# Row-broadcast of the cumulative gate in the gated-delta preparation: from a masked-product matmul to TensorE transposes of the finished sums, with the Pool step and its semaphores removed

A Trainium2 kernel in raw Bass, reviewed for correctness before it was run.

## The reference

~~~python
import jax, jax.numpy as jnp
from jax import lax
import numpy as np
D_MODEL = 1024
BATCH = 1
SEQ = 128
DEPTH = 1
DEC_BATCH = 1
DEC_SEQ = 512
PAST_LEN = 128
GRID_W = 64
CONV_WIDTH = D_MODEL // 2
DN_HEADS = 4
DN_DK = (D_MODEL // 2) // DN_HEADS
DN_DV = (D_MODEL // 2) // DN_HEADS
DN_KEY = DN_HEADS * DN_DK
DN_VAL = DN_HEADS * DN_DV
CHUNK = 64
D_FF = 2816
N_MOD = 9
EPS = 1e-6
PROJ_DIM = 3 * CONV_WIDTH + 2 * DN_KEY + 2 * DN_VAL + 4 * DN_HEADS
SPLITS = [CONV_WIDTH, 2 * CONV_WIDTH, 3 * CONV_WIDTH,
          3 * CONV_WIDTH + 2 * DN_KEY + DN_VAL,
          3 * CONV_WIDTH + 2 * DN_KEY + 2 * DN_VAL]
kernel_name = "hybrid_conv_gdn_macaron_diffusion_step"
def _rmsnorm(x, g):
    xf = x.astype(jnp.float32)
    y = xf * lax.rsqrt(jnp.mean(xf * xf, axis=-1, keepdims=True) + EPS)
    return (y * g.astype(jnp.float32)).astype(x.dtype)
def _l2norm(x):
    return x * lax.rsqrt(jnp.sum(x * x, axis=-1, keepdims=True) + EPS)
def _conv3(x, w):
    zeros = jnp.zeros_like(x[:, :1])
    prev = jnp.concatenate([zeros, x[:, :-1]], axis=1)
    nxt = jnp.concatenate([x[:, 1:], zeros], axis=1)
    return prev * w[0] + x * w[1] + nxt * w[2]
def _swiglu(h, w_in, w_out):
    a, b = jnp.split(h @ w_in, 2, axis=-1)
    return (jax.nn.silu(a) * b) @ w_out
def _gated_delta(q, k, v, beta, g, s0):
    B, L, H, DK = q.shape
    n = L // CHUNK
    to_c = lambda t: t.reshape(B, n, CHUNK, H, -1).transpose(1, 0, 3, 2, 4)
    to_s = lambda t: t.reshape(B, n, CHUNK, H).transpose(1, 0, 3, 2)
    qc, kc, vc = to_c(q * (DK ** -0.5)), to_c(k), to_c(v)
    bc = to_s(beta)
    gc = jnp.cumsum(to_s(g), axis=-1)
    tril = jnp.tril(jnp.ones((CHUNK, CHUNK), bool))
    strict = jnp.tril(jnp.ones((CHUNK, CHUNK), bool), -1)
    diff = gc[..., :, None] - gc[..., None, :]
    decay = jnp.where(tril, jnp.exp(jnp.where(tril, diff, 0.0)), 0.0)
    kb = kc * bc[..., None]
    lmat = jnp.where(strict, jnp.einsum('nbhcd,nbhed->nbhce', kb, kc) * decay, 0.0)
    eye = jnp.eye(CHUNK, dtype=jnp.float32)
    tmat = lax.linalg.triangular_solve(eye + lmat, jnp.broadcast_to(eye, lmat.shape),
                                       left_side=True, lower=True, unit_diagonal=True)
    u = tmat @ (vc * bc[..., None])
    wk = tmat @ (kb * jnp.exp(gc)[..., None])
    qk = jnp.where(tril, jnp.einsum('nbhcd,nbhed->nbhce', qc, kc) * decay, 0.0)
    qg = qc * jnp.exp(gc)[..., None]
    kg = kc * jnp.exp(gc[..., -1:] - gc)[..., None]
    g_last = jnp.exp(gc[..., -1])
    def step(s, inp):
        qg_i, kg_i, u_i, w_i, qk_i, gl_i = inp
        v_new = u_i - w_i @ s
        o = qg_i @ s + qk_i @ v_new
        s = s * gl_i[..., None, None] + jnp.einsum('bhcd,bhce->bhde', kg_i, v_new)
        return s, o
    s_fin, o = lax.scan(step, s0, (qg, kg, u, wk, qk, g_last))
    o = o.transpose(1, 0, 3, 2, 4).reshape(B, L, H, -1)
    return o, s_fin
def _mixer(h, w_in, conv_w, dn_conv_w, a_log, dt_bias, dn_norm, w_out, s0_fwd, s0_bwd, on_grid):
    B, L, _ = h.shape
    f32 = jnp.float32
    proj = h @ w_in
    cb, cc, ch, qkv, z, ab = jnp.split(proj, SPLITS, axis=-1)
    u = cc * ch
    if on_grid:
        rows = L // GRID_W
        u = _conv3(u.reshape(B, rows, GRID_W, CONV_WIDTH), conv_w).reshape(B, L, CONV_WIDTH)
    else:
        u = _conv3(u, conv_w)
    y_conv = cb * u
    qkv = jax.nn.silu(_conv3(qkv, dn_conv_w))
    q, k, v = jnp.split(qkv, [DN_KEY, 2 * DN_KEY], axis=-1)
    q = _l2norm(q.astype(f32).reshape(B, L, DN_HEADS, DN_DK))
    k = _l2norm(k.astype(f32).reshape(B, L, DN_HEADS, DN_DK))
    v = v.astype(f32).reshape(B, L, DN_HEADS, DN_DV)
    ab = ab.astype(f32).reshape(B, L, 4, DN_HEADS)
    A = jnp.exp(a_log.astype(f32))
    dtb = dt_bias.astype(f32)
    g_f = -A[0] * jax.nn.softplus(ab[:, :, 0] + dtb[0])
    beta_f = jax.nn.sigmoid(ab[:, :, 1])
    g_b = -A[1] * jax.nn.softplus(ab[:, :, 2] + dtb[1])
    beta_b = jax.nn.sigmoid(ab[:, :, 3])
    o_f, s_f = _gated_delta(q, k, v, beta_f, g_f, s0_fwd.astype(f32))
    rev = lambda t: t[:, ::-1]
    o_b, s_b = _gated_delta(rev(q), rev(k), rev(v), rev(beta_b), rev(g_b), s0_bwd.astype(f32))
    o = o_f + rev(o_b)
    o = _rmsnorm(o, dn_norm) * jax.nn.silu(z.astype(f32)).reshape(B, L, DN_HEADS, DN_DV)
    y_dn = o.reshape(B, L, DN_VAL).astype(h.dtype)
    out = jnp.concatenate([y_conv, y_dn], axis=-1) @ w_out
    return out, s_f.astype(h.dtype), s_b.astype(h.dtype)
def _layer(x, mod, s0_fwd, s0_bwd, on_grid, norm_ffn1, w_ffn1_in, w_ffn1_out, norm_mix, w_mix_in, conv_w,
           dn_conv_w, dn_a_log, dn_dt_bias, dn_norm, w_mix_out, norm_ffn2, w_ffn2_in, w_ffn2_out):
    sh1, sc1, gt1, sh2, sc2, gt2, sh3, sc3, gt3 = jnp.split(mod, N_MOD, axis=-1)
    h = _rmsnorm(x, norm_ffn1) * (1 + sc1) + sh1
    x = x + 0.5 * gt1 * _swiglu(h, w_ffn1_in, w_ffn1_out)
    h = _rmsnorm(x, norm_mix) * (1 + sc2) + sh2
    m, s_f, s_b = _mixer(h, w_mix_in, conv_w, dn_conv_w, dn_a_log, dn_dt_bias, dn_norm, w_mix_out,
                         s0_fwd, s0_bwd, on_grid)
    x = x + gt2 * m
    h = _rmsnorm(x, norm_ffn2) * (1 + sc3) + sh3
    x = x + 0.5 * gt3 * _swiglu(h, w_ffn2_in, w_ffn2_out)
    return x, s_f, s_b
def setup_inputs(seed: int = 0) -> dict:
    key = jax.random.key(seed)
    ks = jax.random.split(key, 24)
    nrm = lambda k, shape, s: jax.random.normal(k, shape, jnp.float32) * s
    gain = lambda k, shape: 1.0 + 0.02 * jax.random.normal(k, shape, jnp.float32)
    dt = jnp.exp(jax.random.uniform(ks[15], (DEPTH, 2, DN_HEADS), jnp.float32,
                                    np.log(1e-3), np.log(1e-1)))
    return {
        "x_prompt": nrm(ks[0], (BATCH, SEQ, D_MODEL), 1.0),
        "x_sample": nrm(ks[1], (DEC_BATCH, DEC_SEQ, D_MODEL), 1.0),
        "state_dn_fwd": nrm(ks[2], (DEC_BATCH, DEPTH, DN_HEADS, DN_DK, DN_DV), 1.0),
        "state_dn_bwd": nrm(ks[3], (DEC_BATCH, DEPTH, DN_HEADS, DN_DK, DN_DV), 1.0),
        "c": nrm(ks[4], (DEC_BATCH, D_MODEL), 1.0),
        "c_ctx": nrm(ks[5], (D_MODEL,), 1.0),
        "w_ada": nrm(ks[6], (DEPTH, D_MODEL, N_MOD * D_MODEL), 0.5 * D_MODEL ** -0.5),
        "b_ada": nrm(ks[7], (DEPTH, N_MOD * D_MODEL), 0.02),
        "norm_ffn1": gain(ks[8], (DEPTH, D_MODEL)),
        "w_ffn1_in": nrm(ks[9], (DEPTH, D_MODEL, 2 * D_FF), D_MODEL ** -0.5),
        "w_ffn1_out": nrm(ks[10], (DEPTH, D_FF, D_MODEL), D_FF ** -0.5),
        "norm_mix": gain(ks[11], (DEPTH, D_MODEL)),
        "w_mix_in": nrm(ks[12], (DEPTH, D_MODEL, PROJ_DIM), D_MODEL ** -0.5),
        "conv_w": nrm(ks[13], (DEPTH, 3, CONV_WIDTH), 3 ** -0.5),
        "dn_conv_w": nrm(ks[14], (DEPTH, 3, 2 * DN_KEY + DN_VAL), 3 ** -0.5),
        "dn_a_log": jnp.log(jax.random.uniform(ks[16], (DEPTH, 2, DN_HEADS), jnp.float32, 1.0, 16.0)),
        "dn_dt_bias": dt + jnp.log(-jnp.expm1(-dt)),
        "dn_norm": gain(ks[17], (DEPTH, DN_DV)),
        "w_mix_out": nrm(ks[18], (DEPTH, CONV_WIDTH + DN_VAL, D_MODEL), (CONV_WIDTH + DN_VAL) ** -0.5),
        "norm_ffn2": gain(ks[19], (DEPTH, D_MODEL)),
        "w_ffn2_in": nrm(ks[20], (DEPTH, D_MODEL, 2 * D_FF), D_MODEL ** -0.5),
        "w_ffn2_out": nrm(ks[21], (DEPTH, D_FF, D_MODEL), D_FF ** -0.5),
        "norm_final": gain(ks[22], (D_MODEL,)),
    }
def reference(x_prompt, x_sample, state_dn_fwd, state_dn_bwd, c, c_ctx, w_ada, b_ada, norm_ffn1, w_ffn1_in,
              w_ffn1_out, norm_mix, w_mix_in, conv_w, dn_conv_w, dn_a_log, dn_dt_bias, dn_norm, w_mix_out,
              norm_ffn2, w_ffn2_in, w_ffn2_out, norm_final):
    xp, xs = x_prompt, x_sample
    nb = xp.shape[0]
    zero_state = jnp.zeros((nb, DN_HEADS, DN_DK, DN_DV), jnp.float32)
    new_f, new_b = [], []
    for l in range(DEPTH):
        lw = (norm_ffn1[l], w_ffn1_in[l], w_ffn1_out[l], norm_mix[l], w_mix_in[l], conv_w[l], dn_conv_w[l],
              dn_a_log[l], dn_dt_bias[l], dn_norm[l], w_mix_out[l], norm_ffn2[l], w_ffn2_in[l], w_ffn2_out[l])
        mod_ctx = (jax.nn.silu(c_ctx) @ w_ada[l] + b_ada[l])[None, None, :]
        mod_lat = (jax.nn.silu(c) @ w_ada[l] + b_ada[l])[:, None, :]
        xp, sf, sb = _layer(xp, mod_ctx, zero_state, zero_state, False, *lw)
        new_f.append(sf)
        new_b.append(sb)
        xs, _, _ = _layer(xs, mod_lat, state_dn_fwd[:, l], state_dn_bwd[:, l], True, *lw)
    y_prompt = _rmsnorm(xp, norm_final)
    y_sample = _rmsnorm(xs, norm_final)
    new_state_dn_fwd = jnp.stack(new_f, axis=1)
    new_state_dn_bwd = jnp.stack(new_b, axis=1)
    return (y_prompt, y_sample, new_state_dn_fwd, new_state_dn_bwd)
_drawn_inputs = setup_inputs
def setup_inputs(seed=0):
    import zlib
    import numpy as np
    out = dict(_drawn_inputs(seed))
    spreads = {}
    factors = {'state_dn_bwd': 2.887,
     'norm_ffn1': 8.0,
     'dn_norm': 64.0,
     'norm_ffn2': 21.738,
     'norm_final': 7.935}
    for name, (base, spread) in spreads.items():
        noise = np.random.default_rng([zlib.crc32(name.encode()), seed]).standard_normal(out[name].shape)
        drawn = base * np.exp(spread * noise) if base else spread * noise
        out[name] = __import__('jax').numpy.asarray(drawn.astype(out[name].dtype))
    for name, factor in factors.items():
        out[name] = (out[name] * factor).astype(out[name].dtype)
    return out
~~~

## The kernel before

This version passed the check below.

Parts that the change does not touch are left out, as marked.

~~~python
from contextlib import ExitStack
import numpy as np
import concourse.bass as bass
from concourse import mybir
F32 = mybir.dt.float32
F32R = mybir.dt.float32r
BF16 = mybir.dt.bfloat16
ALU = mybir.AluOpType
ACT = mybir.ActivationFunctionType
P = 128
D = 1024
KD = D // P
TP, TS = 128, 512
T = TP + TS
TH = T // 2
NC = T // P
FF = 2816
CUT = 3
TCUT = CUT * P
KF = FF // P
KO = ((0, 8), (8, 15), (15, 22))
NP = (10, 4)
S0 = (0, KF - NP[0])
SE = (S0[1], S0[1] + KF - NP[1])
HEADS = 4
CW = D // 2
# ... lines 27 to 29 left out
NAB = 4 * HEADS
BS = 16
LEV0 = 4
LEVELS = 3
BPC = P // BS
GROUPS_DN = 2 * NC
HPL = BPC * (BS * P + BS)
PREP0 = 11
CONV0, Z_0 = 12, 24
GRID_W = 64
EPS = 1e-6
NEG = -1e30
U_F1I = 0
U_F1O = U_F1I + 2 * NP[0]
U_MI = U_F1O + 3 * KD
U_MO = U_MI + 28
U_F2I = U_MO + KD
U_F2O = U_F2I + 2 * NP[1]
U_END = U_F2O + 3 * KD + 3
U_IN, U_OUT = (U_F1I, U_F2I), (U_F1O, U_F2O)
A_F1I = 0
A_F1O = A_F1I + 2 * NP[0]
A_MI = A_F1O + KD
A_MO = A_MI + 28
A_F2I = A_MO + KD
A_F2O = A_F2I + 2 * NP[1]
A_IN, A_OUT = (A_F1I, A_F2I), (A_F1O, A_F2O)
R_CTX, R_C, R_N1, R_NM, R_N2, R_NF, R_CONV, R_DNC, R_DNN = 0, 8, 16, 24, 32, 40, 48, 60, 96
NROWS = 97
C_ID, C_TRI, C_LEV, C_BLK = 0, P, 3 * P, 3 * P + LEVELS * P
C_NEG = C_BLK + P
C_SUB = C_NEG + 2 * P
C_ROW = C_SUB + BS * BS
NCONST = C_ROW + 8
# ... lines 64 to 84 left out
def hybrid_layer(nc, x_prompt, x_sample, state_f, state_b, c, c_ctx, w_ada, b_ada, norm1, w1i, w1o, norm_mix,
# ... lines 86 to 88 left out
    with ctx:
        sem = lambda name: ctx.enter_context(nc.semaphore(name))
# ... lines 91 to 118 left out
        bada = sb("bada", [P, 9 * KD], F32)
        ident = sb("ident", [P, P], F32)
        ones = sb("ones", [P, 1], F32)
        eps = sb("eps", [P, 1], F32)
        eps_o = sb("eps_o", [P, 1], F32)
        rms = sb("rms", [P, NC], F32)
        assert place["at"] <= 229344, place["at"]
        ones_t = ones[:, 0:1].to_broadcast([P, P])
        KB = 1024
        def raw_of(f, s, q):
# ... lines 129 to 134 left out
        ADA = 4
# ... lines 136 to 139 left out
        B = 4 * T
# ... lines 141 to 153 left out
        cv = sb("cv", [P, T], F32, at=at_g + 42 * B)
        tri = sb("tri", [P, 2, P], F32, at=at_g + 43 * B)
        negb = sb("negb", [P, 2, P], BF16, at=at_g + 43 * B + 1024)
        identb = sb("identb", [P, P], BF16, at=at_g + 43 * B + 1536)
        lev = sb("lev", [P, LEVELS, P], F32, at=at_g + 36 * B)
        blk = sb("blk", [P, P], F32, at=at_g + 36 * B + 1536)
        sel = sb("sel", [P, 2, 4, HEADS * BS], F32, at=at_g + 36 * B + 4096)
        Xm = sb("Xm", [P, HEADS, P], F32, at=at_g + 36 * B + 2048)
        gsm = {}
        off = at_sa
        for name in ("g", "beta", "gc", "ngc", "gt", "gl", "kgs", "t1", "t2", "t3"):
            gsm[name] = sb("s_" + name, [P, 2, NC, HEADS], F32, at=off)
            off += 160
        rows = sb("rows", [P, 8], F32, at=off)
        rc = sb("rc", [P, NC * HEADS], F32, at=off + 32)
        rk = sb("rk", [P, NC * HEADS], F32, at=off + 128)
        off = at_g + 22 * B + 1024
        for name, width in (("ab", NC * NAB), ("adt", 16)):
            gsm[name] = sb(name, [P, width], F32, at=off)
            off += 4 * width
        spots = [at_g + 24 * B + 2048 * i for i in range(10)]
        per = lambda name: [sb(f"{name}{d}", [P, HEADS, P], F32, at=spots.pop(0)) for d in range(2)]
        DT = per("DT")
        gtri = DT
        Erow, LTp, QKp, qgp = per("Erow"), per("LTp"), per("QKp"), per("qgp")
        spots = [at_g + 20 * B + 2048 * i for i in range(2)]
        kep = per("kep")
        sub = {name: sb("sub_" + name, [P, BS, BS], F32, at=at_g + 32 * B + 1024 * i)
               for i, name in enumerate(("u", "n", "x", "xt", "tmp", "mask"))}
        x_of = (sub["x"], sub["x"], sb("sub_x2", [P, BS, BS], F32, at=at_ssq))
        early = [at_g + 32 * B + 6144, at_g + 32 * B + 8192, at_g + 36 * B + 6144, at_g + 36 * B + 8192]
        Tc0, NTa, LT, Rc0 = (sb(n, [P, HEADS, P], F32, at=at) for n, at in zip(("Tc0", "NTa", "LT", "Rc0"), early))
        spots = [at_h + 2048 * i for i in range(20)] + [at_g + 40 * B + 2048 * i for i in range(5)] + \
                [at_g + 8 * B + 2048 * i for i in range(5)]
        one = lambda name: sb(name, [P, HEADS, P], F32, at=spots.pop(0))
        NT = [NTa, one("NTb")]
        Tm = one("Tm")
        Re = [one("Re1"), one("Re2")]
        Rc = [one("Rc1"), one("Rc2")]
        W = per("W")
        QK, qg, ke = (per(n) for n in ("QK", "qg", "ke"))
        kg, VN, VD, Sa, Sb, Sc = (per(n) for n in ("kg", "VN", "VD", "Sa", "Sb", "Sc"))
        keep = lambda name, n: nc.dram_tensor(name, [NC, 2, n], F32).ap()
        d_lt = nc.dram_tensor("d_lt", [(NC + 1) // 2, 2 * HEADS * HPL], F32).ap()
        d_qk, d_qg, d_ke = keep("d_qk", P * CW), keep("d_qg", P * CW), keep("d_ke", P * CW)
        d_sel = nc.dram_tensor("d_sel", [(NC + 1) // 2, 2 * 4 * P * HEADS * BS], F32).ap()
# ... lines 200 to 215 left out
        GB = KF * B
# ... lines 217 to 224 left out
        VB = 4 * 4 * TH
        V = [{n: twin(f"{n}_{f}", [P, 4, TH], at_g + GB + 2 * VB * i, VB) for i, n in enumerate(names)}
# ... lines 227 to 241 left out
        ps = [ctx.enter_context(nc.psum_tensor(f"ps{i}", [P, 512], F32)) for i in range(8)]
        acc = [[ps[2 * s][:, 0:TH], ps[2 * s + 1][:, 0:TH]] for s in (0, 1, 3)]
        accw = [[ps[2 * s][:, 0:TH], ps[2 * s + 1][:, 0:TH + 2]] for s in (0, 1, 3)]
        PART = (slice(0, TH), slice(TH, T))
        PARTW = (slice(0, TH), slice(TH, T + 2))
# ... lines 247 to 250 left out
        in_x = [sem(n) for n in ("in_x0_wab", "in_x1_tri", "in_x2_lev", "in_x3_sf", "in_x4_sb")]
        in_wab, in_tri, in_lev = in_x[0:3]
        WAB_IN, TRI_IN, LEV_IN, S_IN = 16 + 16, 16 + 80, 16 + 48, 16 + 16
        pk_in, solved = sem("pk_in"), sem("solved")
# ... lines 255 to 267 left out
        r_in = [sem("r_in_even"), sem("r_in_odd")]
        sum_rdy, oh_rdy, op_rdy, pr_done = sem("sum_rdy"), sem("oh_rdy"), sem("op_rdy"), sem("pr_done")
        act_ev, dve_ev = sem("act_ev"), sem("dve_ev")
        dve_step = sem("dve_step")
        gain_rdy = sem("gain_rdy")
        def seq(engine):
            count = [0]
            def link(instruction):
                count[0] += 1
                instruction.then_inc(dve_step, 1)
                engine.wait_ge(dve_step, count[0])
            return link
        cv_rdy, qs_rdy, q2_rdy, ssm, ss_rdy, st_rdy, qn_rdy = (sem(n) for n in (
            "cv_rdy", "qs_rdy", "q2_rdy", "ssm", "ss_rdy", "st_rdy", "qn_rdy"))
        k_mm, u_read = sem("k_mm"), sem("u_read")
        cc_rdy, u_rdy, uc_rdy, y_rdy, z_rdy = (sem(n) for n in ("cc_rdy", "u_rdy", "uc_rdy", "y_rdy", "z_rdy"))
        wab_h, wab_rdy, ab_mm, ab_ev = (sem(n) for n in (
            "wab_h", "wab_rdy", "ab_mm", "ab_ev"))
        tok_tr, tok_evA, tok_evB = sem("tok_tr"), sem("tok_evA"), sem("tok_evB")
        act_g, dve_g, gsum = sem("act_g"), sem("dve_g"), sem("gsum")
        pair = lambda n: [sem(f"{n}{d}") for d in range(2)]
        gtri_rdy, row_rdy, erow_rdy, rowm, kk_rdy, dt_rdy, lt_rdy, qk_rdy = (pair(n) for n in (
            "gtri_rdy", "row_rdy", "erow_rdy", "rowm", "kk_rdy", "dt_rdy", "lt_rdy", "qk_rdy"))
        x_mm, xm_rdy, tr_mm, tt_mm, t_rdy, lev_rdy = (sem(n) for n in (
            "x_mm", "xm_rdy", "tr_mm", "tt_mm", "t_rdy", "lev_rdy"))
        t0_rdy, r0_rdy = (lambda n: (lev_rdy, 7 * n + 1)), (lambda n: (lev_rdy, 7 * n + 3))
        q_rdy, nt_rdy = (lambda n, i: (lev_rdy, 7 * n + 4 + i)), (lambda n, m: (lev_rdy, 7 * n + (2, 6, 7)[m]))
        re_rdy, rc_rdy, eq_rdy, e_rdy, wa_rdy, wc_rdy, ls_rdy = (sem(n) for n in (
            "re_rdy", "rc_rdy", "eq_rdy", "e_rdy", "wa_rdy", "wc_rdy", "ls_rdy"))
        in_sel, st_sel, SEL_ST = pair("in_sel"), sem("st_sel"), 16 * 8
        st_lt, in_lt = sem("st_lt"), sem("in_lt")
        st_qk, in_ke, in_qk = (pair(n) for n in ("st_qk", "in_ke", "in_qk"))
        kg_rdy, qg_rdy, w_mm, wt_rdy, v_mm, vn_rdy, o_mm, o_read, s_mm, s_rdy = (pair(n) for n in (
            "kg_rdy", "qg_rdy", "w_mm", "wt_rdy", "v_mm", "vn_rdy", "o_mm", "o_read", "s_mm", "s_rdy"))
        osq_rdy, oq_rdy, osum, ort_rdy, orr_rdy, oz_rdy, ob_mm, on_rdy, yh_rdy, yl_rdy = (sem(n) for n in (
            "osq_rdy", "oq_rdy", "osum", "ort_rdy", "orr_rdy", "oz_rdy", "ob_mm", "on_rdy", "yh_rdy", "yl_rdy"))
        xg_rdy, y_tr, y_ev, y_fin, out_done = (sem(n) for n in (
            "xg_rdy", "y_tr", "y_ev", "y_fin", "out_done"))
        GROUPS = ((0, 0, TP), (1, TP, T))
        u2_rdy, u3_rdy, c22_rdy, c21_rdy, c12_rdy = ((lambda s, i=i: (dve_ev, 5 * s + (i + 1))) for i in range(5))
        p1_rdy, c11_rdy, as_rdy = ((lambda s, i=i: (act_ev, 3 * s + (i + 1))) for i in range(3))
        g_made = lambda f, i: (gp_rdy, i + (KF * f + 1))
        g_before = lambda f, s: g_made(f, s + (NP[f] - 1 - S0[f]))
        n_rdy, tsum = (lambda f, k: (vsum, 12 * f + k + 1)), (lambda f, n: (vsum, 12 * f + KD + n + 1))
# ... lines 312 to 314 left out
        PIECES = ((0, 0, TP, 0, 0), (0, TP, TH, 1, TP), (1, 0, TH, 1, TH))
# ... lines 316 to 321 left out
        def qkv_tile(n):
            return n + 4 if n < 4 else n - 4 if n < 8 else n
        def chunk(n, d):
            return n if n == 0 or d == 0 else NC - n
        def o_first(n, d):
            c0 = chunk(n, d)
            return d == 0 if c0 == 0 or chunk(n, 0) == chunk(n, 1) else n < (c0 if d else NC - c0)
        ODONE, EARLY = (0, 3, 2, 4, 1), 3
        block = ctx.enter_context(nc.Block())
        @block.sync
        def _(sp):
# ... lines 333 to 399 left out
            def prep_store(g):
                n, d = divmod(g, 2)
                if d == 1:
                    sp.wait_ge(ls_rdy, n + 1)
                    sp.dma_start(lt_view(n), LTp[1][:, :, :]).then_inc(st_lt, 16)
                sp.wait_ge(qk_rdy[d], n + 1)
                sp.dma_start(view(d_qk[n, d], [[CW, P], [1, CW]]), QKp[d][:, :, :]).then_inc(st_qk[d], 16)
                if n > 0:
# ... lines 408 to 450 left out
            for n in range(28):
                col = strip_col(n)
                load_w(U_MI + n, n % 2, w_mi_v[:, :, col:col + P], KD)
                if n == 1:
                    sp.wait_ge(mm_done, U_MI)
                    sp.dma_start(wab[:, :, :], w_mi_v[:, :, AB0:AB0 + NAB]).then_inc(in_wab, 16)
                    sp.dma_start(tri[:, :, :], consts[:, C_TRI:C_TRI + 2 * P].rearrange("p (a b) -> p a b", a=2)
                                 ).then_inc(in_tri, 16)
                    sp.dma_start(negf[:, :, :], consts[:, C_NEG:C_NEG + 2 * P].rearrange("p (a b) -> p a b", a=2)
                                 ).then_inc(in_tri, 16)
                    sp.dma_start(sub["mask"][:, :, :], consts[:, C_SUB:C_SUB + BS * BS].rearrange(
                        "p (a b) -> p a b", a=BS)).then_inc(in_tri, 16)
                    sp.dma_start(gsm["adt"][:, 0:8], a_log.rearrange("a b h -> a (b h)").to_broadcast([P, 8])
                                 ).then_inc(in_tri, 16)
                    sp.dma_start(gsm["adt"][:, 8:16], dt_bias.rearrange("a b h -> a (b h)").to_broadcast([P, 8])
                                 ).then_inc(in_tri, 16)
                g = n - PREP0 - 4
                if g == 8:
# ... lines 469 to 542 left out
        def _(pe):
# ... lines 544 to 587 left out
            pe.wait_ge(in_vec, 10 * 16)
            pe.transpose(ps[0][:, 0:NROWS], vrow[:, :], ident[0:NROWS, 0:NROWS])
            pe.transpose(ps[0][:, P:P + 9 * KD], brow[:, :], ident[0:9 * KD, 0:9 * KD]).then_inc(vec_tr, 1)
            for t in range(2, NC):
                turn_x(t)
# ... lines 593 to 614 left out
            def ada_turn(n, blocks):
# ... lines 616 to 618 left out
                for b in range(blocks):
                    last = pe.transpose(adat[:, b * P:b * P + P], ada_r[:, b * P:b * P + P], ident[:, :])
                last.then_inc(ada_tr, 1)
            pe.wait_ge(vec_rdy, 3)
# ... lines 623 to 688 left out
            def seven(f, s, q):
                X, Y, Z, W = xyzw[q]
# ... lines 691 to 728 left out
                def wait(j):
                    if j == 0:
                        pe.wait_ge(*c11_rdy(SE[f] - 1))
                        pe.wait_ge(*u2_rdy(SE[f] - 1))
                    elif j == 1:
                        pe.wait_ge(*c21_rdy(SE[f] - 1))
                        pe.wait_ge(*c12_rdy(SE[f] - 1))
                return wait
            strassen(0)
            def swiglu_out(u0, a0, g0, g_hi, g_lo, before=lambda j: None, after=lambda j: None, upto=KD):
                for j in range(upto):
                    s = j % 2
                    before(j)
                    acc_wait(a0 // 2 + j // 2, s)
                    for b, (k0, k1) in enumerate(KO):
                        unit(u0 + 3 * j + b, (3 * j + b) % 2, k1 - k0, g_hi, g_lo, s, start=b == 0, stop=b == 2, k0=k0,
                             h_wait=(lambda k, k0=k0: (g_rdy, g0 + k0 + k + 1)) if j == 0 else None, wide=False)
                    after(j)
            swiglu_out(U_F1O, A_F1O, 0, g2_hi, g2_lo, banks_free(0))
            hs = lambda t, h: t[:, h * P:h * P + P]
            def row(n, d):
                pe.wait_ge(gtri_rdy[d], n + 1)
                if n == 0:
                    pe.wait_ge(qn_rdy, NC)
                if n > 0:
                    pe.wait_ge(dt_rdy[d], n)
                pe.matmul(ps[4 + d][:, :], ones_t, gtri[d][:, :, :], start=True, stop=True).then_inc(row_rdy[d], 1)
            def mask_row(n, d):
                if n > 0:
                    pe.wait_ge(erow_rdy[d], n)
                pe.matmul(ps[4 + d][:, :], identb[:, :], negb[:, d:d + 1, :].to_broadcast([P, HEADS, P]),
                          start=False, stop=True, skip_group_check=True).then_inc(rowm[d], 1)
            def products(n, d):
                t = chunk(n, d) * P
                if n == 0 and d == 0:
                    pe.wait_ge(qn_rdy, NC)
                    pe.wait_ge(dve_g, 2)
                else:
                    pe.wait_ge(lt_rdy[1 - d], n + d)
                    pe.wait_ge(qk_rdy[1 - d], n + d)
                for h in range(HEADS):
                    kt = qkv[:, 4 + h, t:t + P]
                    pe.matmul(hs(ps[6], h), kt, kt, start=True, stop=True)
                    last = pe.matmul(hs(ps[7], h), kt, qkv[:, h, t:t + P], start=True, stop=True)
                last.then_inc(kk_rdy[d], 1)
            def k_spread(t):
                pe.wait_ge(st_rdy, 1)
                if t > 1:
                    pe.wait_ge(qn_rdy, t - 1)
                for h in range(HEADS):
                    i = HEADS * t + h
                    last = pe.transpose(hs(ps[4 + t % 2], h), rk[:, i:i + 1].to_broadcast([P, P]), ident[:, :])
                last.then_inc(k_mm, 1)
            def gate_sums():
                pe.wait_ge(dve_g, 1)
                pe.wait_ge(in_tri, TRI_IN)
                for d in range(2):
                    gv = gsm["g"][:, d].rearrange("p c h -> p (c h)")
                    pe.matmul(ps[7][:, 32 * d:32 * d + 20], tri[:, d, :], gv, start=True, stop=True)
                    last = pe.matmul(ps[7][:, 64 + 32 * d:64 + 32 * d + 20], ones_t, gv, start=True, stop=True)
                last.then_inc(gsum, 1)
            def tokens(t):
                if t == 0:
                    pe.wait_ge(qs_rdy, 12)
                    for d in range(2):
                        pe.wait_ge(dt_rdy[d], NC)
                for isv in range(2):
                    if t > 0:
                        pe.wait_ge((tok_evA, tok_evB)[isv], t)
                    for h in range(HEADS):
                        last = pe.transpose(ps[5 if isv else 4 if t < 2 else 1][:, h * P:h * P + P],
                                            qkv[:, (8 if isv else 4) + h, t * P:t * P + P], ident[:, :])
                    last.then_inc(tok_tr, 1)
            bank = [[ps[4 * d + i] for i in range(4)] for d in range(2)]
            x_bank, u_bank, t_bank = ps[3], ps[7], ps[0]
            def level_x(n, m):
# ... lines 805 to 811 left out
                for h in range(HEADS):
                    last = pe.matmul(hs(ps[6] if n == 0 and m == 0 else x_bank, h), NT[(3 * n + m) % 2][:, h, :], (Tm if m else Tc0)[:, h, :],
                                     start=True, stop=True)
                last.then_inc(x_mm, 1)
# ... lines 816 to 821 left out
            for n in range(2, 28):
# ... lines 823 to 843 left out
                if n == 8:
                    pe.wait_ge(ab_ev, 1)
                    for t in range(NC):
                        for i in range(2):
                            last = pe.matmul(ps[6][:, t * NAB:(t + 1) * NAB], abt[:, t * P:t * P + P],
                                             ident[0:2 * NAB, i * NAB:(i + 1) * NAB], start=i == 0, stop=i == 1)
                    last.then_inc(ab_mm, 1)
                if 8 <= n <= 10:
                    for t in range(2 * (n - 8), min(2 * (n - 8) + 2, NC)):
                        k_spread(t)
                g = n - PREP0 - 1
                if 0 <= g < GROUPS_DN:
                    mask_row(*divmod(g, 2))
                    products(*divmod(g, 2))
                if 0 <= g + 1 < GROUPS_DN:
                    row(*divmod(g + 1, 2))
                if n == 25:
                    tokens(0)
                if n == 26:
                    tokens(1)
                    for d in range(2):
                        pe.wait_ge(lt_rdy[d], NC)
                        pe.wait_ge(qk_rdy[d], NC)
                    level_x(0, 0)
            acc_wait(A_MO // 2, 0)
            def level_tr(n, m):
# ... lines 870 to 876 left out
                for h in range(HEADS):
                    last = pe.matmul(hs(u_bank, h), Xm[:, h, :], (Rc0, Rc[0], Rc[1])[m][:, h, :], start=True, stop=True)
                last.then_inc(tr_mm, 1)
            def turn_r(n, m):
# ... lines 881 to 883 left out
                for h in range(HEADS):
                    last = pe.transpose(hs(t_bank, h), Re[m][:, h, :], ident[:, :])
                last.then_inc(tt_mm, 1)
            def w_product(n, d, s_in):
# ... lines 888 to 891 left out
                for h in range(HEADS):
                    last = pe.matmul(hs(bank[d][1], h), ke[d][:, h, :], s_in[:, h, :], start=True, stop=True)
                last.then_inc(w_mm[d], 1)
            def v_product(n, d):
# ... lines 896 to 899 left out
                for h in range(HEADS):
                    rhs = VD[d][:, h, :] if n > 0 else hs(vtok[:, chunk(n, d), :], h)
                    last = pe.matmul(hs(bank[d][1], h), W[d][:, h, :], rhs, start=True, stop=True)
                last.then_inc(v_mm[d], 1)
            def s_product(n, d):
                pe.wait_ge(vn_rdy[d], n + 1)
                pe.wait_ge(kg_rdy[d], n + 1)
                for h in range(HEADS):
                    last = pe.matmul(hs(bank[d][1], h), kg[d][:, h, :], VN[d][:, h, :], start=True, stop=True)
                last.then_inc(s_mm[d], 1)
            def o_product(n, d, half):
# ... lines 911 to 915 left out
                for h in range(2 * half, 2 * half + 2):
                    if n == 0:
                        last = pe.matmul(hs(bank[0][2], h), VN[d][:, h, :], QK[d][:, h, :], start=d == 0 and h == 0, stop=d == 1,
                                         skip_group_check=True)
                    else:
# ... lines 921 to 1084 left out
        def _(act):
            def split_hi(u, slot, kt, u_half, first=False):
# ... lines 1087 to 1089 left out
                nc.scalar.activation(w_hi[:, slot, 0:kt * P], w_raw[:, slot, 0:kt * P], ACT.Copy
                                     ).then_inc(hi_ready, 1)
            act.dma_start(ident[:, :], consts[:, C_ID:C_ID + P]).then_inc(in_id, 16)
            act.dma_start(vrow[R_CTX:R_CTX + 8, :], c_ctx.rearrange("(k p) -> k p", p=P)).then_inc(in_vec, 16)
            act.dma_start(vrow[R_C:R_C + 8, :], c[0].rearrange("(k p) -> k p", p=P)).then_inc(in_vec, 16)
# ... lines 1095 to 1205 left out
            def seven(f, s, q, prep=True, before_c11=lambda: None):
                X, Y, Z, W = xyzw[q]
# ... lines 1208 to 1316 left out
            for n in range(28):
# ... lines 1318 to 1321 left out
                if n == 9:
                    act.wait_ge(ab_ev, 4)
                    nc.scalar.activation(gsm["t1"][:, :, :, :], gsm["t1"][:, :, :, :], ACT.Exp).then_inc(act_g, 1)
                    nc.scalar.activation(gsm["beta"][:, :, :, :], gsm["t3"][:, :, :, :], ACT.Exp).then_inc(act_g, 1)
                    act.wait_ge(in_tri, TRI_IN)
                    nc.scalar.activation(gsm["adt"][:, 0:8], gsm["adt"][:, 0:8], ACT.Exp).then_inc(act_g, 1)
                    act.wait_ge(act_g, 3)
                    nc.scalar.activation(gsm["t1"][:, :, :, :], gsm["t1"][:, :, :, :], ACT.Ln, bias=1.0
                                         ).then_inc(act_g, 1)
                if n == PREP0:
                    act.wait_ge(dve_g, 2)
                    nc.scalar.activation(gsm["gl"][:, :, :, :], gsm["gt"][:, :, :, :], ACT.Exp)
                    nc.scalar.activation(gsm["kgs"][:, :, :, :], gsm["t2"][:, :, :, :], ACT.Exp).then_inc(act_g, 1)
                if n == 26:
                    tok(0)
                if n == 27:
                    tok(1)
                    x_out(0, 0)
                g = n - PREP0 - 1
                if 2 <= g < GROUPS_DN:
                    m, d = divmod(g, 2)
                    act.wait_ge(row_rdy[d], m + 1)
                    if m > 1:
                        act.wait_ge(qg_rdy[d], m - 1)
                    nc.scalar.activation(flat(Erow[d]), ps[4 + d][:, :], ACT.Exp).then_inc(erow_rdy[d], 1)
                g -= 1
                if 0 <= g < GROUPS_DN:
                    m, d = divmod(g, 2)
                    act.wait_ge(rowm[d], m + 1)
                    for h in range(HEADS):
                        last = nc.scalar.activation(DT[d][:, h, :], ps[4 + d][:, h * P:h * P + P], ACT.Exp,
                                                    bias=gsm["ngc"][:, d, chunk(m, d), h:h + 1])
                    last.then_inc(dt_rdy[d], 1)
                if n == 7:
                    act.wait_ge(ssm, 4)
                    nc.scalar.activation(rk[:, :], ps[4][:, 0:NC * HEADS], ACT.Sqrt, bias=eps[:, :]).then_inc(ss_rdy, 1)
                if n > 1:
                    split_mix(n)
                if n < CONV0:
                    act.wait_ge(*evicted)
                    if n > 0:
                        act.wait_ge(uc_rdy, n)
                        act.wait_ge(qs_rdy, n)
                    biased(cc, ACT.Identity).then_inc(pb_rdy, 1)
                    act.wait_ge(pb_rdy, n + 1)
                    tile = qkv_tile(n)
                    tap = vec[:, R_DNC + 12 + tile:R_DNC + 13 + tile]
                    nc.scalar.activation(cv[:, :], cc[:, :], ACT.Identity, scale=tap).then_inc(cv_rdy, 1)
                    act.wait_ge(uc_rdy, n + 1)
                    nc.scalar.activation(qkv[:, tile, :], cv[:, :], ACT.Silu).then_inc(qs_rdy, 1)
                    if n < 4:
# ... lines 1373 to 1405 left out
            def o_out(n, d):
                act.wait_ge(o_mm[1 if n == 0 else d], n + 1)
                nc.scalar.activation(ot[:, :, chunk(n, d) * P:chunk(n, d) * P + P], ps[4 * d + 2][:, :].rearrange(
                    "p (h j) -> p h j", h=HEADS), ACT.Copy).then_inc(o_read[d], 1)
            def first_state(d):
# ... lines 1411 to 1532 left out
            L = 3 * (KD - 1)
# ... lines 1534 to 1550 left out
        def _(dve):
# ... lines 1552 to 1688 left out
            def seven(f, s, q, prep=True, before_c21=lambda: None):
                X, Y, Z, W = xyzw[q]
# ... lines 1691 to 1853 left out
            G = gsm
            def gates_first():
                dve.wait_ge(ab_mm, 2)
                dve.wait_ge(in_tri, TRI_IN)
                ab4 = G["ab"][:, :].rearrange("p (c a h) -> p a c h", c=NC, a=4)
                link(nc.vector.tensor_copy(G["ab"][:, :], ps[6][:, 0:NC * NAB]))
# ... lines 1860 to 1870 left out
            def gates_second():
                dve.wait_ge(act_g, 4)
                link(nc.vector.tensor_tensor(G["t2"][:, :, :, :], G["t2"][:, :, :, :], G["t1"][:, :, :, :], ALU.add))
                for d in range(2):
                    A = G["adt"][:, 4 * d:4 * d + 4].rearrange("p (a h) -> p a h", a=1).to_broadcast([P, NC, HEADS])
                    last = nc.vector.tensor_tensor(G["g"][:, d], G["t2"][:, d], A, ALU.mult)
                link(last)
                nc.vector.tensor_scalar(G["g"][:, :, :, :], G["g"][:, :, :, :], -1.0, None, ALU.mult
                                        ).then_inc(dve_g, 1)
                link(nc.vector.tensor_scalar(G["t3"][:, :, :, :], G["beta"][:, :, :, :], 1.0, None, ALU.add))
                link(nc.vector.reciprocal(G["beta"][:, :, :, :], G["t3"][:, :, :, :]))
# ... lines 1882 to 1892 left out
            def prepare(n, d):
                dve.wait_ge(kk_rdy[d], n + 1)
                dve.wait_ge(dt_rdy[d], n + 1)
                if n > 0:
                    if d == 1:
                        dve.wait_ge(st_lt, 16 * n)
                    dve.wait_ge(st_qk[d], 16 * (3 * n - 2))
                for h in range(HEADS):
                    last = nc.vector.scalar_tensor_tensor(
                        out=LTp[d][:, h, :], in0=ps[6][:, h * P:h * P + P], scalar=G["beta"][:, d, chunk(n, d), h:h + 1],
                        in1=DT[d][:, h, :], op0=ALU.mult, op1=ALU.mult)
                last.then_inc(lt_rdy[d], 1)
                nc.vector.tensor_tensor(flat(QKp[d]), ps[7][:, :], flat(DT[d]), ALU.mult).then_inc(qk_rdy[d], 1)
                if d == 1:
                    for e in range(2):
                        dve.wait_ge(lt_rdy[e], n + 1)
                    nc.vector.tensor_tensor(flat(LTp[1]), flat(LTp[1]), flat(LTp[0]), ALU.add).then_inc(ls_rdy, 1)
            def sub_start(b):
                dve.wait_ge(pk_in, 64 * (b + 1))
                if b == 0:
                    dve.wait_ge(in_tri, TRI_IN)
                elif b == 1:
                    dve.wait_ge(st_sel, SEL_ST)
# ... lines 1916 to 1943 left out
            for n in range(28):
# ... lines 1945 to 1948 left out
                if n == 6:
                    dve.wait_ge(in_tri, TRI_IN)
                    nc.vector.tensor_copy(negb[:, :, :], negf[:, :, :])
                    link(nc.vector.tensor_copy(identb[:, :], ident[:, :]))
# ... lines 1953 to 2092 left out
            def v_less(n, d):
                dve.wait_ge(w_mm[d], n)
                if n > 1:
                    dve.wait_ge(v_mm[d], n)
                nc.vector.tensor_tensor(flat(VD[d]), vtok[:, chunk(n, d), :], bank[d][1][:, :], ALU.subtract
                                        ).then_inc(wt_rdy[d], 1)
            def o_out(n, d):
                c0 = chunk(n, d)
                dve.wait_ge(o_mm[d], n + 1)
                dst = ot[:, :, c0 * P:c0 * P + P]
# ... lines 2103 to 2215 left out
            L = 3 * (KD - 1)
# ... lines 2217 to 2229 left out
                nc.vector.tensor_scalar(yo[:, t, :], yo[:, t, :], rfin[:, t:t + 1], None, ALU.mult).then_inc(y_fin, 1)
            split_out(U_F2O, L + 1)
            add_squares(3, KD - 2)
            split_out(U_F2O, L + 2)
            split_out(U_F2O, L + 3)
            residual_part(ps[2], ((0, 0, TP, 0), (1, TP, TCUT, TP)), U_F2O + L + 3)
            split_out(U_F2O, L + 4)
            add_squares(3, KD - 1, 0, TCUT)
            split_out(U_F2O, L + 5)
            invert_last(0, 0, CUT)
            scale_row(0, 0)
            scale_row(0, 2)
            residual_part(ps[0], ((1, TCUT, T, 0),), U_F2O + L + 6)
            add_squares(3, KD, TCUT, T)
            invert_last(1, CUT, NC)
            scale_row(1, 4)
        @block.gpsimd
        def _(pool):
            G = gsm
            bc = lambda t, d, c0: t[:, d, c0, :].rearrange("p (h a) -> p h a", a=1).to_broadcast([P, HEADS, P])
            rep = lambda m: m.rearrange("p (a j) -> p a j", a=1).to_broadcast([P, HEADS, P])
            pool.wait_ge(dve_g, 1)
            pool.wait_ge(in_tri, TRI_IN)
            def decayed_qk(n, d):
                c0 = chunk(n, d)
                pool.wait_ge(erow_rdy[d], n)
                pool.wait_ge(qn_rdy, NC)
                if n > 1:
                    pool.wait_ge(st_qk[d], 16 * (3 * n - 2))
                nc.gpsimd.tensor_tensor(qgp[d][:, :, :], qkv[:, 0:4, c0 * P:c0 * P + P], Erow[d][:, :, :], ALU.mult)
                nc.gpsimd.tensor_tensor(kep[d][:, :, :], qkv[:, 4:8, c0 * P:c0 * P + P], Erow[d][:, :, :], ALU.mult
                                        ).then_inc(qg_rdy[d], 1)
            for g in range(GROUPS_DN + 1):
                n, d = divmod(g, 2)
                if g < GROUPS_DN:
                    if n > 0:
                        pool.wait_ge(lt_rdy[d], n)
                        pool.wait_ge(qk_rdy[d], n)
                    nc.gpsimd.tensor_tensor(gtri[d][:, :, :], rep(tri[:, d, :]), bc(G["g"], d, chunk(n, d)), ALU.mult
                                            ).then_inc(gtri_rdy[d], 1)
                if g > 2:
                    decayed_qk(*divmod(g - 1, 2))
            pool.wait_ge(in_lev, LEV_IN)
            blk4 = blk[:, :].rearrange("p (a b c) -> p a b c", a=1, b=BPC).to_broadcast([P, HEADS, BPC, BS])
            def expand(dst, n, i):
                src = sel[:, n % 2, i, :].rearrange("p (h a c) -> p h a c", h=HEADS, a=1)
                return nc.gpsimd.tensor_tensor(dst[:, :, :].rearrange("p h (b c) -> p h b c", c=BS),
                                               src.to_broadcast([P, HEADS, BPC, BS]), blk4, ALU.mult)
            def mask(n, m):
                i = 3 * n + m
                if m == 0:
                    pool.wait_ge(in_lt, 16 * (n + 1))
                if i > 1:
                    pool.wait_ge(x_mm, i - 1)
                nc.gpsimd.tensor_tensor(NT[i % 2][:, :, :], LT[:, :, :], rep(lev[:, m, :]), ALU.mult).then_inc(lev_rdy, 1)
            def keys(n):
                if n == 0:
                    pool.wait_ge(act_g, 5)
                    pool.wait_ge(act_g, 5)
                    pool.wait_ge(tok_evA, NC)
                    pool.wait_ge(y_rdy, 4)
                for d in range(2):
                    kt = ktok[:, chunk(n, d), :].rearrange("p (h j) -> p h j", h=HEADS)
                    if n > 0:
                        pool.wait_ge(s_mm[d], n)
                    nc.gpsimd.tensor_tensor(kg[d][:, :, :], kt, bc(G["kgs"], d, chunk(n, d)), ALU.mult
                                            ).then_inc(kg_rdy[d], 1)
            for n in range(NC):
                pool.wait_ge(in_sel[n % 2], 32 * (n // 2 + 1))
                if n > 0:
                    pool.wait_ge(x_mm, 3 * n - 2)
                expand(Tc0, n, 0).then_inc(lev_rdy, 1)
                mask(n, 0)
                if n > 0:
                    pool.wait_ge(tr_mm, 3 * n - 2)
                expand(Rc0, n, 1).then_inc(lev_rdy, 1)
                if n == 0:
                    pool.wait_ge(mm_done, U_MO)
                    pool.wait_ge(tok_tr, 1)
                if n > 0:
                    pool.wait_ge(tt_mm, 2 * n - 1)
                    pool.wait_ge(eq_rdy, 2 * n)
                expand(Re[0], n, 2).then_inc(lev_rdy, 1)
                if n > 0:
                    pool.wait_ge(tr_mm, 3 * n - 1)
                    pool.wait_ge(e_rdy, 2 * n)
                expand(Rc[0], n, 3).then_inc(lev_rdy, 1)
                if n > 0:
# ... lines 2318 to 2320 left out
            for d in range(2):
                pool.wait_ge(kg_rdy[d], NC - 1)
            for k in range(4):
                pool.wait_ge(yh_rdy, k + 1)
                nc.gpsimd.tensor_tensor(yc_lo[:, k, :], yc[:, k, :], yc_hi[:, k, :].bitcast(F32), ALU.subtract
                                        ).then_inc(yl_rdy, 1)
            for i in range(EARLY):
                oc = ot[:, :, ODONE[i] * P:ODONE[i] * P + P]
                pool.wait_ge(osq_rdy, i + 1)
                nc.gpsimd.tensor_tensor(oc, oc, zs[:, :, ODONE[i] * P:ODONE[i] * P + P], ALU.mult).then_inc(oz_rdy, 1)
_INS = ["x_prompt", "x_sample", "state_dn_fwd", "state_dn_bwd", "c", "c_ctx", "w_ada", "b_ada", "norm_ffn1",
        "w_ffn1_in", "w_ffn1_out", "norm_mix", "w_mix_in", "conv_w", "dn_conv_w", "dn_a_log", "dn_dt_bias", "dn_norm",
        "w_mix_out", "norm_ffn2", "w_ffn2_in", "w_ffn2_out", "norm_final"]
_OUTS = [(1, TP, D), (1, TS, D), (1, 1, HEADS, P, P), (1, 1, HEADS, P, P)]
def kernel(**inputs):
# ... lines 2336 to 2339 left out
    for name in _INS:
        a = np.ascontiguousarray(inputs[name])
        arrays[f"in_{name}"] = a
        args.append(nc.dram_tensor(f"in_{name}", a.shape, mybir.dt.from_np(a.dtype), kind="ExternalInput").ap())
    arrays["in_consts"] = constants()
    args.append(nc.dram_tensor("in_consts", (P, NCONST), F32, kind="ExternalInput").ap())
    for i, shape in enumerate(_OUTS):
        args.append(nc.dram_tensor(f"out_{i}", shape, F32, kind="ExternalOutput").ap())
# ... lines 2348 to 2351 left out
~~~

## The change

The decay preparation needs the cumulative log-gate of each head laid along the free axis and repeated on every partition. Earlier, Pool built `tri * g` for each chunk and direction, and a ones-matmul summed it. The new code reuses the column sums already in `gsm["gc"]`: it transposes each head's column, broadcast to [P, P], into `ps[4 + d]`. This removes the `gtri` product from Pool along with the `gtri_rdy` handshake, and the guard on reusing `DT` moves to ScalarE.

~~~diff
--- before.py
+++ after.py
@@ -173,9 +173,8 @@
             off += 4 * width
         spots = [at_g + 24 * B + 2048 * i for i in range(10)]
         per = lambda name: [sb(f"{name}{d}", [P, HEADS, P], F32, at=spots.pop(0)) for d in range(2)]
         DT = per("DT")
-        gtri = DT
         Erow, LTp, QKp, qgp = per("Erow"), per("LTp"), per("QKp"), per("qgp")
         spots = [at_g + 20 * B + 2048 * i for i in range(2)]
         kep = per("kep")
         sub = {name: sb("sub_" + name, [P, BS, BS], F32, at=at_g + 32 * B + 1024 * i)
@@ -285,10 +284,10 @@
             "wab_h", "wab_rdy", "ab_mm", "ab_ev"))
         tok_tr, tok_evA, tok_evB = sem("tok_tr"), sem("tok_evA"), sem("tok_evB")
         act_g, dve_g, gsum = sem("act_g"), sem("dve_g"), sem("gsum")
         pair = lambda n: [sem(f"{n}{d}") for d in range(2)]
-        gtri_rdy, row_rdy, erow_rdy, rowm, kk_rdy, dt_rdy, lt_rdy, qk_rdy = (pair(n) for n in (
-            "gtri_rdy", "row_rdy", "erow_rdy", "rowm", "kk_rdy", "dt_rdy", "lt_rdy", "qk_rdy"))
+        row_rdy, erow_rdy, rowm, kk_rdy, dt_rdy, lt_rdy, qk_rdy = (pair(n) for n in (
+            "row_rdy", "erow_rdy", "rowm", "kk_rdy", "dt_rdy", "lt_rdy", "qk_rdy"))
         x_mm, xm_rdy, tr_mm, tt_mm, t_rdy, lev_rdy = (sem(n) for n in (
             "x_mm", "xm_rdy", "tr_mm", "tt_mm", "t_rdy", "lev_rdy"))
         t0_rdy, r0_rdy = (lambda n: (lev_rdy, 7 * n + 1)), (lambda n: (lev_rdy, 7 * n + 3))
         q_rdy, nt_rdy = (lambda n, i: (lev_rdy, 7 * n + 4 + i)), (lambda n, m: (lev_rdy, 7 * n + (2, 6, 7)[m]))
@@ -746,14 +745,17 @@
                     after(j)
             swiglu_out(U_F1O, A_F1O, 0, g2_hi, g2_lo, banks_free(0))
             hs = lambda t, h: t[:, h * P:h * P + P]
             def row(n, d):
-                pe.wait_ge(gtri_rdy[d], n + 1)
                 if n == 0:
                     pe.wait_ge(qn_rdy, NC)
-                if n > 0:
+                    pe.wait_ge(dve_g, 2)
+                else:
                     pe.wait_ge(dt_rdy[d], n)
-                pe.matmul(ps[4 + d][:, :], ones_t, gtri[d][:, :, :], start=True, stop=True).then_inc(row_rdy[d], 1)
+                for h in range(HEADS):
+                    last = pe.transpose(hs(ps[4 + d], h), gsm["gc"][:, d, chunk(n, d), h:h + 1].to_broadcast([P, P]),
+                                        ident[:, :])
+                last.then_inc(row_rdy[d], 1)
             def mask_row(n, d):
                 if n > 0:
                     pe.wait_ge(erow_rdy[d], n)
                 pe.matmul(ps[4 + d][:, :], identb[:, :], negb[:, d:d + 1, :].to_broadcast([P, HEADS, P]),
@@ -1347,8 +1349,11 @@
                 g -= 1
                 if 0 <= g < GROUPS_DN:
                     m, d = divmod(g, 2)
                     act.wait_ge(rowm[d], m + 1)
+                    if m > 0:
+                        act.wait_ge(lt_rdy[d], m)
+                        act.wait_ge(qk_rdy[d], m)
                     for h in range(HEADS):
                         last = nc.scalar.activation(DT[d][:, h, :], ps[4 + d][:, h * P:h * P + P], ACT.Exp,
                                                     bias=gsm["ngc"][:, d, chunk(m, d), h:h + 1])
                     last.then_inc(dt_rdy[d], 1)
@@ -2247,10 +2252,8 @@
         def _(pool):
             G = gsm
             bc = lambda t, d, c0: t[:, d, c0, :].rearrange("p (h a) -> p h a", a=1).to_broadcast([P, HEADS, P])
             rep = lambda m: m.rearrange("p (a j) -> p a j", a=1).to_broadcast([P, HEADS, P])
-            pool.wait_ge(dve_g, 1)
-            pool.wait_ge(in_tri, TRI_IN)
             def decayed_qk(n, d):
                 c0 = chunk(n, d)
                 pool.wait_ge(erow_rdy[d], n)
                 pool.wait_ge(qn_rdy, NC)
@@ -2258,18 +2261,10 @@
                     pool.wait_ge(st_qk[d], 16 * (3 * n - 2))
                 nc.gpsimd.tensor_tensor(qgp[d][:, :, :], qkv[:, 0:4, c0 * P:c0 * P + P], Erow[d][:, :, :], ALU.mult)
                 nc.gpsimd.tensor_tensor(kep[d][:, :, :], qkv[:, 4:8, c0 * P:c0 * P + P], Erow[d][:, :, :], ALU.mult
                                         ).then_inc(qg_rdy[d], 1)
-            for g in range(GROUPS_DN + 1):
-                n, d = divmod(g, 2)
-                if g < GROUPS_DN:
-                    if n > 0:
-                        pool.wait_ge(lt_rdy[d], n)
-                        pool.wait_ge(qk_rdy[d], n)
-                    nc.gpsimd.tensor_tensor(gtri[d][:, :, :], rep(tri[:, d, :]), bc(G["g"], d, chunk(n, d)), ALU.mult
-                                            ).then_inc(gtri_rdy[d], 1)
-                if g > 2:
-                    decayed_qk(*divmod(g - 1, 2))
+            for g in range(2, GROUPS_DN):
+                decayed_qk(*divmod(g, 2))
             pool.wait_ge(in_lev, LEV_IN)
             blk4 = blk[:, :].rearrange("p (a b c) -> p a b c", a=1, b=BPC).to_broadcast([P, HEADS, BPC, BS])
             def expand(dst, n, i):
                 src = sel[:, n % 2, i, :].rearrange("p (h a c) -> p h a c", h=HEADS, a=1)
~~~

## The check

The check is the build for the chip, then a run in the instruction-level simulator with its race detector on. The run must end, and the outputs must be finite and agree with the reference within bounds. The ways it can end:

A. it passes
B. a data race: two accesses to the same memory (SBUF, PSUM or DRAM) that nothing orders, a PSUM bank conflict among them
C. a semaphore race: a wait that different increments can meet, or an increment or clear that is not ordered with a wait and can change what the wait sees
D. deadlock or hang: instructions wait on each other for ever, whether the build finds the cycle, the simulator stops, or the run times out
E. NaN or inf turns up in an output or on the way
F. wrong values: finite, but they differ from the reference by more than the check allows
G. a read of memory that was never written or still holds another tile's data, or an access out of bounds
H. the build refuses the kernel: no space, an operand or instruction that the hardware rules do not allow, or a check of the builder such as low-precision accumulation
I. the chip stops the program with an error

## The review, before the run

**Values of the new row.** `gate_sums` forms gc[j] as the sum over p of tri[p,j]·g[p]. The old row was `ones_t` against `tri * g`, which is the same sum. Transposing a column broadcast gives out[j,i] = gc[i], as wanted. `k_spread` already uses the same operand form, `rk[:, i:i+1].to_broadcast([P, P])`, so the shape and build are safe.

**gc before it is read.** Row 0 now waits `dve_g` 2. ScalarE waits for that same value at `n == PREP0`, ahead of `split_mix(11)`. The row at n = 11 therefore appears to add no cycle, though the call site of `gate_sums` is not shown.

**DT reuse.** ScalarE writes `DT[d]` and DVE's `prepare` reads it twice. The new waits `lt_rdy[d] >= m` and `qk_rdy[d] >= m` cover both reads of trip m-1. Pool held the same condition earlier in the chain, so nothing waits longer in a circle. For m = 0, ScalarE has already passed `dve_g` 2 and `in_tri`, which is at least what Pool waited for.

**Bank ownership.** `row(n,d)` waits `dt_rdy[d] >= n`, so the previous DT read is over. `mask_row` waits `erow_rdy[d] >= n`, so Erow is read before the mask lands. Row 0 waits `qn_rdy` NC, which frees the banks from `k_spread`.

**Pool.** `decayed_qk` still covers g = 2..9. It waits `erow_rdy` and `qn_rdy`, and `st_qk` from n = 2. Its first write follows row 1 on TensorE, so older readers of that memory are done. Later Pool steps keep their own waits (`in_sel`, `in_lt`, `mm_done`, `act_g`).

**Written-bits in `ps[4 + d]`: the least trusted place.** Before, one matmul with `start=True` covered all 512 columns and set every bit. `mask_row` with `start=False` then added the mask everywhere.

Now four transposes write 128 columns each. None passes a start flag, so each presumably opens its own group. The Trainium skill's PSUM page says that such a write clears the bits of the whole 2 KiB bank in the quadrants it touches, leaves the data, and sets bits only on its own columns.

After head 3's transpose, columns 384–511 have bits set and columns 0–383 have them clear. The mask matmul therefore adds on head 3 and overwrites heads 0–2 with plain 0 or `NEG`.

The kernel itself shows that the simulator follows this rule. `o_product` uses `start=d == 0 and h == 0` and relies on the first head's clear to make the other heads overwrite. `k_spread` has the same four transposes but never accumulates afterwards, so it is not a precedent. `skip_group_check=True` silences the group check. Erow reads the bank before the mask and stays right.

**Effect.** For heads 0–2, DT becomes exp(0 + ngc) = exp(-gc_j) on kept entries instead of exp(gc_i - gc_j).
- gc is negative and falls over 128 tokens. With A up to 16 and a mean softplus near 0.16 for the largest dt, -gc can reach about 300. fp32 exp overflows past about 88.7.
- A moderate head, with A near 8 and softplus near 0.018, reaches about 18, so DT reaches about 6e7.
- These entries feed `LTp`, and the triangular inverse multiplies chains of them. Overflow follows there even if the exp itself stayed finite.
- Inf times the zeros of the block masks, or inf minus inf, gives NaN. It reaches the states and, through the RMS norm, the outputs.

Finite but wrong values remain possible only if every affected head decays very slowly. A pass would need the transposes to leave the bank's bits set.

Chances: A 7%, B 4%, C 1%, D 2%, E 66%, F 17%, G 1%, H 1%, I 1%.

Forecast: E

## The result

The version produced NaN or inf.

~~~text
NonfiniteError: dt.float32@ps5_set+128:[[512, 128], [1, 128]]_acted has 36 nonfinite elements, 0.2197265625%
~~~

## The repair

A later version passed the same check. Against the failing version:

~~~diff
--- before.py
+++ after.py
@@ -746,20 +746,20 @@
             swiglu_out(U_F1O, A_F1O, 0, g2_hi, g2_lo, banks_free(0))
             hs = lambda t, h: t[:, h * P:h * P + P]
             def row(n, d):
                 if n == 0:
                     pe.wait_ge(qn_rdy, NC)
                     pe.wait_ge(dve_g, 2)
                 else:
                     pe.wait_ge(dt_rdy[d], n)
                 for h in range(HEADS):
-                    last = pe.transpose(hs(ps[4 + d], h), gsm["gc"][:, d, chunk(n, d), h:h + 1].to_broadcast([P, P]),
-                                        ident[:, :])
+                    last = pe.matmul(hs(ps[4 + d], h), gsm["gc"][:, d, chunk(n, d), h:h + 1].to_broadcast([P, P]),
+                                     ident[:, :], start=h == 0, stop=True, is_transpose=True, skip_group_check=True)
                 last.then_inc(row_rdy[d], 1)
             def mask_row(n, d):
                 if n > 0:
                     pe.wait_ge(erow_rdy[d], n)
                 pe.matmul(ps[4 + d][:, :], identb[:, :], negb[:, d:d + 1, :].to_broadcast([P, HEADS, P]),
                           start=False, stop=True, skip_group_check=True).then_inc(rowm[d], 1)
             def products(n, d):
                 t = chunk(n, d) * P
                 if n == 0 and d == 0:
~~~

## Why

**Cause.** The new `row` ends in four calls of `pe.transpose(hs(ps[4 + d], h), ...)`, one per head, each covering 128 of the bank's 512 columns. None of them passes a start flag, and the repair and the symptom indicate that each opened its own accumulation group. A start write clears the written-bits of the whole 2 KiB bank in the quadrants it touches. It leaves the data and sets the bits of its own columns only.

After h = 0 to 3, only columns 384–511 still have their bits set. Columns 0–383 hold the right gc values with cleared bits.

`mask_row` then runs one matmul over all 512 columns with `start=False`. It adds the mask on head 3 and overwrites heads 0 to 2. The old `row` was a single 512-column matmul with `start=True`, so every bit was set and the mask was added everywhere. `skip_group_check=True` on the mask matmul switched off the group check for it in both versions.

**How the message comes about.** ScalarE computes `DT[d][:, h, :]` as Exp of `ps[4 + d][:, h * P:h * P + P]` with bias `ngc`, which is -gc of the partition. On an overwritten head, a kept entry becomes exp(0 - gc_j) instead of exp(gc_i - gc_j). The intended exponent is at most zero on kept entries, rounding aside. The actual one grows with the decay summed so far, and fp32 exp overflows past about 88.7.

The message names `ps5` at offset 128 with 128 columns. That is d = 1, h = 1, one of the overwritten heads, and it matches the per-head read for `DT`. The `Erow` activation reads all 512 columns at once.

The count fits as well: 36 of 16384 is 0.2197265625 %. For d = 1 the sum runs backwards, so -gc is largest in partition 0, and partition j keeps columns 0 to j. If partitions 0 to 7 overflow, the bad entries number 1 + 2 + ... + 8 = 36. The mask constants are not printed, so that triangle is inferred from the reference, which keeps the diagonal.

`Erow` stays right, because `mask_row` waits for `erow_rdy` when n > 0 and Erow reads the bank before the mask lands.

**Repair.** The effective part is `start=h == 0`. Head 0 clears the bank's bits once. Heads 1 to 3 find their bits clear, overwrite, and set them. All 512 columns are then marked, and the mask matmul adds on every head. This cures the arithmetic rather than quieting the check.

`is_transpose=True` keeps the operation a transpose now that it is spelled through `pe.matmul`, the call that takes a start flag here. `skip_group_check=True` only concerns the group check. `stop=True` plays no part in which columns accumulate. The row waits on `dve_g` and `dt_rdy`, ScalarE's new `lt_rdy` and `qk_rdy` waits and the shortened Pool loop were left as they were. The repaired version passed with them, so they were not at fault.

**Not settled.** The body of `pe.transpose` is not printed, so its flag is inferred from the repair and the symptom. The message does not say which chunk overflowed, nor whether all 36 elements are inf.

## On a chip

It would do harm on a chip as well: the mask would replace gc on three of four heads, and the decay factors would be wrong or infinite with no error raised. This rests on the inferred start flag and on the Trainium skill's PSUM page, which gives the bank-wide clear by a start write and the overwrite where a bit is clear as measured on trn2, and reports that an fp32 transpose does set its own bits. This kernel itself was not run on a chip.

## The review in hindsight

The review named the cause and chose the right letter. The deciding step was counting which bits survive: "After head 3's transpose, columns 384–511 have bits set and columns 0–383 have them clear." It checked the rule against code that had already passed, `start=d == 0 and h == 0` in `o_product`, and it set `k_spread` aside because it never accumulates afterwards.

It then carried the bits through to exp(-gc_j) and the 88.7 limit, which is what separated E from F. The word "presumably" for the missing start flag was fair, since `pe.transpose` is not printed; the repair bears it out. The further route to overflow through the triangular inverse was not needed, because the exp itself went nonfinite first.

## What to carry to other kernels

When one wide matmul that opens an accumulation group is split into several narrower writes to the same PSUM bank, recount the written-bits before any later `start=False` write. Within one bank and quadrant, a start flag on any narrow write after the first clears the bits of the earlier ones, and the later write then replaces their data. On trn2 a transpose of 1- or 2-byte elements clears the bank's bits whatever its flag, so moving the flag does not mend those. A transpose helper with no visible start flag deserves the same question, and existing uses of it that never accumulate afterwards prove nothing. `skip_group_check=True` on the accumulating write means that this count has to be done by hand.
